# A change to a kernel

A Trainium2 kernel in Tile. Each change is traced through the code before it is run; then its result is given, and at the end why.

## The inputs

From the reference program:

~~~python
D_MODEL = 1024
BATCH = 1
SEQ = 256
DEPTH = 2
GRID_W = 64
CTX_LEN = 256
CHUNK = 128
EPS = 1e-6
ROPE_THETA = 10000.0
N_MOD = 9
A_WIDTH = D_MODEL // 2
A_GROUPS = 8
A_GROUP_DIM = A_WIDTH // A_GROUPS
ATT_HEADS = 8
ATT_KV_HEADS = 2
ATT_GROUP = ATT_HEADS // ATT_KV_HEADS
ATT_HEAD_DIM = (D_MODEL // 2) // ATT_HEADS
ATT_Q = ATT_HEADS * ATT_HEAD_DIM
ATT_KV = ATT_KV_HEADS * ATT_HEAD_DIM
EVEN_IN = 2 * A_WIDTH + ATT_Q + 2 * ATT_KV
EVEN_CAT = A_WIDTH + ATT_Q
ML_HEADS = 8
ML_QK_DIM = (D_MODEL // 2) // ML_HEADS
ML_V_DIM = D_MODEL // ML_HEADS
ML_QK = ML_HEADS * ML_QK_DIM
ML_V = ML_HEADS * ML_V_DIM
CONV_WIDTH = 3
ODD_IN = 2 * ML_QK + 2 * ML_V + 4 * ML_HEADS
FFN_HIDDEN = ((8 * D_MODEL // 3 + 127) // 128) * 128
N_EVEN = (DEPTH + 1) // 2
N_ODD = DEPTH // 2
kernel_name = "hybrid_gmlp_gqa_mlstm_dit_trunk"
_drawn_inputs = setup_inputs
def setup_inputs(seed: int = 0) -> dict:
    key = jax.random.key(seed)
    ks = jax.random.split(key, 24)
    def nrm(k, shape, scale=1.0):
        return jax.random.normal(k, shape, jnp.float32) * scale
    d, f = D_MODEL, FFN_HIDDEN
    gi = nrm(ks[18], (N_ODD, 2, ML_HEADS), 0.1)
    gf = jnp.linspace(3.0, 6.0, ML_HEADS, dtype=jnp.float32) + nrm(ks[19], (N_ODD, 2, ML_HEADS), 0.1)
    ml_gate_b = jnp.stack([gi[:, 0], gf[:, 0], gi[:, 1], gf[:, 1]], axis=1).reshape(N_ODD, 4 * ML_HEADS)
    return {
        "x": nrm(ks[0], (BATCH, SEQ, d)),
        "c": nrm(ks[1], (BATCH, d)),
        "ctx": nrm(ks[2], (BATCH, CTX_LEN, d)),
        "c_ctx": nrm(ks[3], (d,)),
        "mod_w": nrm(ks[4], (DEPTH, d, N_MOD * d), 0.5 * d ** -0.5),
        "mod_b": nrm(ks[5], (DEPTH, N_MOD * d), 0.1),
        "norm_g": 1.0 + nrm(ks[6], (DEPTH, 3, d), 0.1),
        "ffn_w13": nrm(ks[7], (DEPTH, 2, d, 2 * f), d ** -0.5),
        "ffn_w2": nrm(ks[8], (DEPTH, 2, f, d), f ** -0.5),
        "ab_w_in": nrm(ks[9], (N_EVEN, d, EVEN_IN), d ** -0.5),
        "ab_gate_norm_g": 1.0 + nrm(ks[10], (N_EVEN, A_WIDTH), 0.1),
        "ab_spatial_w": nrm(ks[11], (N_EVEN, A_GROUPS, CHUNK, CHUNK), CHUNK ** -0.5),
        "ab_spatial_b": 1.0 + nrm(ks[12], (N_EVEN, A_GROUPS, CHUNK), 0.1),
        "ab_q_norm_g": 1.0 + nrm(ks[13], (N_EVEN, ATT_HEAD_DIM), 0.1),
        "ab_k_norm_g": 1.0 + nrm(ks[14], (N_EVEN, ATT_HEAD_DIM), 0.1),
        "ab_w_out": nrm(ks[15], (N_EVEN, EVEN_CAT, d), EVEN_CAT ** -0.5),
        "ml_w_in": nrm(ks[16], (N_ODD, d, ODD_IN), d ** -0.5),
        "ml_conv_w": nrm(ks[17], (N_ODD, CONV_WIDTH, 2 * ML_QK), CONV_WIDTH ** -0.5),
        "ml_gate_b": ml_gate_b,
        "ml_out_norm_g": 1.0 + nrm(ks[20], (N_ODD, ML_V), 0.1),
        "ml_w_out": nrm(ks[21], (N_ODD, ML_V, d), ML_V ** -0.5),
        "final_norm_g": 1.0 + nrm(ks[22], (d,), 0.1),
    }
def setup_inputs(seed=0):
    import zlib
    import numpy as np
    out = dict(_drawn_inputs(seed))
    spreads = {}
    factors = {'ab_gate_norm_g': 3.298,
     'ab_spatial_b': 3.44,
     'ab_q_norm_g': 8.0,
     'ab_k_norm_g': 8.0,
     'ml_out_norm_g': 3.347}
    for name, (base, spread) in spreads.items():
        noise = np.random.default_rng([zlib.crc32(name.encode()), seed]).standard_normal(out[name].shape)
        drawn = base * np.exp(spread * noise) if base else spread * noise
        out[name] = jnp.asarray(drawn.astype(out[name].dtype))
    for name, factor in factors.items():
        out[name] = (out[name] * factor).astype(out[name].dtype)
    return out
~~~

## The kernel

This version passes the check below. Parts that the changes do not touch are left out, as marked.

~~~python
from contextlib import ExitStack
import concourse.bass as bass
import concourse.tile as tile
from concourse import mybir
from concourse.masks import make_identity
from concourse._compat import with_exitstack
F32 = mybir.dt.float32
F32R = mybir.dt.float32r
AF = mybir.ActivationFunctionType
ALU = mybir.AluOpType
AX = mybir.AxisListType
PSUM = bass.MemoryType.PSUM
P = 128
D = 1024
KD = D // P
T = 512
HT = 256
FH = 2816
KF = FH // P
# ... lines 20 to 32 stand in the diff
CHUNKS = ((0, 12), (12, 22))
MAXG = 12
POKES = (1, 3)
# ... lines 36 to 39 left out
def tile_trunk(
# ... lines 41 to 46 left out
    mod_w: bass.AP,
# ... lines 48 to 66 left out
):
# ... lines 68 to 72 left out
    const = ctx.enter_context(tc.tile_pool(name="const", bufs=1))
    zp = ctx.enter_context(tc.tile_pool(name="zp", bufs=1))
    rawp = ctx.enter_context(tc.tile_pool(name="rawp", bufs=4))
    whp = ctx.enter_context(tc.tile_pool(name="whp", bufs=NWH))
    tmp = ctx.enter_context(tc.tile_pool(name="tmp", bufs=2))
# ... lines 78 to 83 left out
    def wraw(src, k0, nk, c0, ncol, p=None):
        raw = (p or rawp).tile([P, 2048], F32, tag="raw", name="raw", bufs=7 if p else 4)
        v = raw[:, : nk * ncol].rearrange("p (k c) -> p k c", c=ncol)
        nc.sync.dma_start(
            out=v,
            in_=src[k0 * P : (k0 + nk) * P, c0 : c0 + ncol].rearrange("(k p) c -> p k c", p=P),
        )
        return v
# ... lines 92 to 99 left out
        pe.matmul(ps, ah, bh, start=start, stop=False)
        pe.matmul(ps, ah, bl, start=False, stop=False)
        pe.matmul(ps, al, bh, start=False, stop=stop)
# ... lines 103 to 118 left out
    xin = xstack.enter_context(tc.tile_pool(name="xin", bufs=4))
# ... lines 120 to 125 left out
    def load_mod(k):
        raw = xin.tile([P, KD, 2, P], F32, tag="raw", name="mod0", bufs=7)
        for v in range(2):
            nc.sync.dma_start(
                out=raw[:, :, v],
                in_=mod_w[0][:, v * D + k * P : v * D + (k + 1) * P].rearrange("(k p) c -> p k c", p=P),
            )
        return raw
# ... lines 134 to 143 left out
    brs = []
    for l in range(2):
        br = xin.tile([72, P], F32, tag="brows", name="brows", bufs=2)
# ... lines 147 to 154 stand in the diff
        act.activation(sq, xt, AF.Square, accum_out=stat[:, t : t + 1])
        for g in range(2):
            pt = bank("xT_ps")
# ... lines 158 to 164 left out
    def silu_c():
        ps = abank("c_ps")
        tr(ps[:, :16], crow, 16)
        act.activation(s_st[:, :, SOFF], ps[:, 0:8], AF.Silu)
        act.activation(s_st[:, :, SOFF + 1], ps[:, 8:16], AF.Silu)
    cols = const.tile([P, 84], F32, name="cols")
# ... lines 171 to 174 left out
    modb = const.tile([P, 2, 72], F32, name="modb")
    def columns():
        ps = abank("cols_ps")
# ... lines 178 to 182 left out
    modT = [const.tile([P, 72, 2], F32, name=f"modT{l}") for l in range(2)]
    def mod_round(k, raw):
        ps = abank("mod_ps")
        for i in range(4):
            for j in range(4):
# ... lines 188 to 194 stand in the diff
                    tile_position=(0, 32 * j),
                )
        return ps
    def mod_out(k, ps):
        sb = xin.tile([P, P], F32, tag="mod_sb", name="mod_sb", bufs=1)
        act.copy(sb, ps[:, :P])
        pt = abank("modT_ps")
        tr(pt[:, :P], sb)
        part = tmp.tile([P, 2, 2], F32, tag="mod_part", name="mod_part")
        pv = pt[:, :P].rearrange("p (k v c) -> p k v c", k=2, v=2)[:, :, :, 0:2]
# ... lines 205 to 249 stand in the diff
            tr(pt[:, v * P : (v + 1) * P], sb[:, v * P : (v + 1) * P])
        for v in range(nv):
            dve.tensor_tensor(
                modT[l][:, o, v].rearrange("p (i j) -> p i j", j=4),
                pt[:, v * P : (v + 1) * P].rearrange("p (j i) -> p i j", j=4)[:, :n],
# ... lines 255 to 287 stand in the diff
            modT[l][:, o].rearrange("p (m b) v -> p m b v", b=4),
            red.rearrange("p b (m v) -> p m b v", v=2),
# ... lines 290 to 320 stand in the diff
    def stats_from(acc, half):
        part, last = acc["sum"], acc["last"][half]
        st = abank("st_ps")
        for t in range(2):
            c0 = half * HT + t * P
            pe.matmul(st[:, t : t + 1], part[:, c0 : c0 + P], ones[:, 0:1], start=True, stop=False)
            pe.matmul(st[:, t : t + 1], last[:, t * P : (t + 1) * P], ones[:, 0:1], start=False, stop=True)
        return st[:, 0:2]
    pend = []
    def poke():
        if pend:
            pend.pop(0)()
    def settle():
        while pend:
            poke()
    def rstd(ssq):
        rs = tmp.tile([P, 2], F32, tag="rs", name="rs")
        rstd_of(rs, ssq, 1.0 / D)
        return rs
    def spread(rs):
        bc = abank("bc_ps")
        for t in range(2):
            dg = tmp.tile([P, P], F32, tag="diag", name="diag")
# ... lines 344 to 346 left out
    def norm_z(l, i, half, bc, A, ks, z):
        B = mvec(l, 3 * i)
        sl = slice(half * HT, (half + 1) * HT)
# ... lines 350 to 366 left out
    def norm_A(A, l, i, ks):
        n = ks.stop - ks.start
        nv = 1 if (l, 2 * (3 * i + 1)) >= LATROUND else 2
# ... lines 370 to 382 left out
        for half in range(2):
# ... lines 384 to 400 left out
            sq = tmp.tile([P, T], F32, tag="sil", name="sq", bufs=NSIL)
# ... lines 402 to 404 left out
            sq = tmp.tile([P, HT], F32, tag="sil", name="sqlast", bufs=NSIL)
            act.activation(sq[:, :n], hT[:, d, c0 : c0 + n], AF.Square)
            acc["last"][c0 // HT] = sq
    def new_acc():
        return {"sum": tmp.tile([P, T], F32, tag="acc", name="acc", bufs=1), "last": {}}
    class Next:
        def __init__(self, l, i, halves=2):
# ... lines 412 to 431 left out
        def half(self, acc, half):
# ... lines 433 to 445 left out
    class Final:
# ... lines 447 to 449 left out
        def feature(self, d):
            if self.hg is None:
# ... lines 452 to 454 left out
        def turn(self, hf):
# ... lines 456 to 460 left out
        def finish(self, acc):
            rs = rstd(stats_from(acc, 0))
            self.turn(1)
            for hf in range(2):
                for t in range(2):
                    o = self.ot[:, hf * 2 + t, :512]
                    if t == 0:
                        act.activation(o, self.ps[hf, t], AF.Copy, scale=rs[:, t : t + 1])
# ... lines 469 to 484 stand in the diff
                sil = tmp.tile([P, T], F32, tag="sil", name="sil", bufs=NSIL)
                act.activation(sil[:, :N], pg[:, :N], AF.Silu)
                dve.tensor_tensor(sil[:, :N], sil[:, :N], pu[:, :N], op=ALU.mult)
                act.copy(hh[:, f], sil[:, :N])
                dve.tensor_tensor(hl[:, f], sil[:, :N], hh[:, f].bitcast(F32), op=ALU.subtract)
            def hidden_raw(f, pg, pu):
                col = hp.tile([P, 2], F32, tag="col", name="col", bufs=2)
                gu = hp.tile([P, 2, HT], F32, tag="gu", name="gu", bufs=2)
                for n, ps in enumerate((pg, pu)):
                    dve.tensor_copy(col[:, n : n + 1], ps[:, HT : HT + 1])
                    dve.tensor_tensor(gu[:, n], ps[:, :HT], raw.bc, op=ALU.mult)
                sil = tmp.tile([P, T], F32, tag="sil", name="sil", bufs=NSIL)
                act.activation(sil[:, :HT], gu[:, 0], AF.Silu, bias=col[:, 0:1])
                dve.scalar_tensor_tensor(sil[:, :HT], gu[:, 1], col[:, 1:2], sil[:, :HT], op0=ALU.add, op1=ALU.mult)
                act.copy(hh[:, f], sil[:, :HT])
                dve.tensor_tensor(hl[:, f], sil[:, :HT], hh[:, f].bitcast(F32), op=ALU.subtract)
            for cc in range(KF // 2):
                if cc == 0 and first is not None:
                    for j in range(2):
                        hidden(j, first[0][2 * j], first[0][2 * j + 1])
                    continue
                if cc == 1 and first is not None:
# ... lines 507 to 511 left out
                if cc == 0:
# ... lines 513 to 528 left out
                    for n, (c0, c1) in enumerate(parts):
# ... lines 530 to 532 left out
                        if n == len(parts) - 1:
                            settle()
                        for a, k in order:
                            if a == 0 and k in POKES:
                                poke()
                            mm3(
                                pss[a][:, c0:c1], ws[a][0][:, k], ws[a][1][:, k],
                                z[0][:, k, c0:c1], z[1][:, k, c0:c1], k == 0, k == KD - 1,
# ... lines 541 to 543 left out
                else:
                    for j in range(2):
                        if cc == 1 and j == 0 and first is not None:
                            continue
                        pss = []
                        for r in (rg, ru):
                            wh, wl = wsplit(r[:, :, j * P : (j + 1) * P], KD, P)
                            ps = abank("ps") if raw is not None and cc == 1 else bank()
                            for k in range(KD):
# ... lines 553 to 559 stand in the diff
                last = dp == KD // 2 - 1
                for half, (c0, c1) in enumerate([(0, HT), (HT, T)] if last and N == T else [(0, N)]):
                    pss = [bank() for _ in range(2)]
                    for k0, nk in ((0, 8), (8, 7), (15, 7)):
                        if final is not None and last and k0 == 15:
                            final.turn(0)
                        r = wraw(w2[l, i], k0, nk, dp * 256, 256)
                        for j in range(2):
                            wh, wl = wsplit(r[:, :, j * P : (j + 1) * P], nk, P)
                            for k in range(nk):
                                kk = k0 + k
                                if half == 1 and j == 0 and kk in (2, 6):
                                    poke()
                                mm3(
# ... lines 574 to 584 stand in the diff
                            final.feature(dp * 2 + j)
                    if last and nxt is not None:
# ... lines 587 to 603 stand in the diff
            lat, ctx = slice(0, HT), slice(HT, T)
            lo4, hi4 = slice(0, 4), slice(4, 8)
            B = {"B11": (lo4, lat), "B21": (hi4, lat), "B22": (hi4, ctx), "T1": (lo4, ctx)}
            mov = {n: (z[0][:, ks, ts], z[1][:, ks, ts]) for n, (ks, ts) in B.items()}
            for n in ("T2", "T3", "T4"):
                mov[n] = tuple(hp.tile([P, 4, HT], F32R, name=f"{n}{p}") for p in "hl")
# ... lines 610 to 613 left out
            def z_sum(t, n, ts):
                for m, ks in enumerate((lo4, hi4)):
                    dve.tensor_tensor(t[:, 4 * m : 4 * m + 4], z[0][:, ks, ts].bitcast(F32), z[1][:, ks, ts].bitcast(F32), op=ALU.add)
            def z_tile(name):
                zf[name] = rawp.tile([P, KD, HT], F32, tag="raw", name=name, bufs=4)
                return zf[name]
            def combos():
# ... lines 621 to 624 left out
                dve.tensor_tensor(b22, b22, b11, op=ALU.add)
# ... lines 626 to 637 left out
            def src(cc, u, kh):
                c0 = (1 - u) * FH + cc * 256
                return W[kh * 512 : (kh + 1) * 512, c0 : c0 + 256].rearrange("(k p) c -> p k c", p=P)
            def half_tile(t, n):
                return t[:, n * 1024 : (n + 1) * 1024].rearrange("p (k c) -> p k c", c=256)
            class Pair:
                def __init__(self, cc):
                    self.cc = cc
                    self.w = {}
                    r = rawp.tile([P, 2048], F32, tag="raw", name="rsum", bufs=4)
                    self.raw = {"S3": half_tile(r, 0), "S1": half_tile(r, 1)}
# ... lines 649 to 655 stand in the diff
                def split(self, n):
                    raw = self.raw
                    if n == "S1":
                        dve.tensor_tensor(raw["S1"], raw["S1"], raw["g2"], op=ALU.add)
                    if n == "S2":
                        dve.tensor_tensor(raw["S3"], raw["a1"], raw["S1"], op=ALU.add)
                        dve.tensor_tensor(raw["a1"], raw["S3"], raw["g2"], op=ALU.add)
                    if n == "S4":
                        dve.tensor_tensor(raw["a1"], raw["a1"], raw["a2"], op=ALU.add)
                    self.w[n] = wsplit(raw["a1" if n in ("S2", "S4") else n], 4, 256)
            def product(ps, w, m, fresh):
                wh, wl = w
                mh, ml = mov[m]
                for j in range(2):
                    cs = slice(j * P, (j + 1) * P)
                    o = ps[:, j * HT : (j + 1) * HT]
                    for k in range(4):
                        for n, (a, b) in enumerate(((wh, mh), (wh, ml), (wl, mh))):
                            pe.matmul(
# ... lines 675 to 679 left out
                                skip_group_check=True,
                            )
            def store(f, n, h, ts):
                h3 = h.rearrange("p (j t) -> p j t", j=n)
# ... lines 684 to 698 stand in the diff
                def plain_up():
                    product(a, w["a2"], "B21", True)
# ... lines 701 to 703 left out
                    d = abank("pd")
                    product(d, w["S4"], "B22", True)
# ... lines 706 to 712 stand in the diff
                    nx.plain()
                if early:
                    pr.split("S3")
# ... lines 716 to 722 stand in the diff
                elif not early:
                    plain_up()
                dve.tensor_tensor(u3, u3, c, op=ALU.add)
                act.activation(u3, u3, AF.Silu, scale=-1.0)
                if not early:
                    pr.split("S4")
                product(b, w["g2"], "T4", False)
                sl = tmp.tile([P, T], F32, tag="sil", name="sl", bufs=NSIL)
                act.activation(sl, b, AF.Silu, scale=-1.0)
                if nx:
                    nx.split("a2")
                dve.tensor_tensor(s1, s1, a, op=ALU.add)
                if early:
                    dve.tensor_tensor(u2, u2, d, op=ALU.add)
                else:
                    product(c, w["S4"], "B22", False)
                dve.tensor_tensor(s1, s1, sl, op=ALU.mult)
                store(f, 2, s1, lat)
                if nx:
                    nx.split("S2")
                dve.tensor_tensor(u2, u2, c, op=ALU.add)
                dve.tensor_tensor(u2, u2, u3, op=ALU.mult)
                store(f, 2, u2, ctx)
            def hidden(f, pg, pu):
                sil = sil_tile("sil")
# ... lines 748 to 761 left out
            if first is not None:
# ... lines 763 to 765 left out
                cc = 2
                for n, ts in (("zlat", lat), ("zctx", ctx)):
                    z_sum(z_tile(n), n, ts)
                pr = Pair(cc)
# ... lines 770 to 775 left out
            else:
# ... lines 777 to 779 left out
                cc = 1
                z_sum(z_tile("zlat"), "zlat", lat)
                zctx[0] = z_tile("zctx")
                pr = Pair(cc)
                for n, ts in enumerate((lat, ctx)):
# ... lines 785 to 787 left out
                    if n == 1:
# ... lines 789 to 791 left out
                        pr.plain()
# ... lines 793 to 796 left out
                for n in ("a1", "a2", "S2", "S4"):
                    pr.split(n)
# ... lines 799 to 802 left out
            gate = tmp.tile([P, KD, 2], F32, tag="gate", name="gate")
            for ch, (f0, f1) in enumerate(CHUNKS):
                open_pair(pr)
                while cc * 2 < f1:
                    nx = Pair(cc + 1) if (cc + 1) * 2 < f1 else None
                    pair_products(pr, nx, cc * 2 - f0, ahead.pop())
                    ahead.append(False)
                    pr = nx
# ... lines 811 to 826 stand in the diff
                                "(k p) c -> p k c", p=P
                            ),
                        )
                        return wsplit(v, n, 256)
                    pss = [bank() for _ in range(2)]
                    kept = {}
                    for half, ts in enumerate((lat, ctx) if last else (slice(0, T),)):
                        for k0, n in blocks:
                            if k0 not in kept:
                                kept[k0] = load_block(k0, n)
                            wh, wl = kept[k0]
                            for j in range(2):
                                cs = slice(j * P, (j + 1) * P)
                                for k in range(n):
                                    kk = k0 + k
                                    if half == 1 and j == 0 and kk in (2, 6):
                                        poke()
                                    mm3(
# ... lines 845 to 860 stand in the diff
                        if ch == 0 and dp == 0:
                            late.append(finish)
                        else:
                            finish()
# ... lines 865 to 870 stand in the diff
    def fm_weights(src, c0):
        r = wraw(src, 0, KD, c0, 256)
        return [wsplit(r[:, :, j * P : (j + 1) * P], KD, P) for j in range(2)]
    def fm_body(ws, z, N, consume, between=None):
        for j in range(2):
            wh, wl = ws[j]
            ps = bank()
            for k in range(KD):
                mm3(ps[:, :N], wh[:, k], wl[:, k], z[0][:, k, :N], z[1][:, k, :N], k == 0, k == KD - 1)
                if k == 3 and N == T:
                    yield
                if k == 3 and between is not None:
                    between()
            consume(j, ps[:, :N])
            yield
    def tm_weights(src, c0):
        r = wraw(src, 0, KD, c0, 256)
        return [wsplit(r[:, 4 * s : 4 * s + 4, :], 4, 256) for s in range(2)]
    def tm_tile(ws, t, z, consume, between=None):
        ps = bank()
        o = ps[:, :256]
        sl = slice(t * P, (t + 1) * P)
# ... lines 893 to 907 left out
        for n, (_, body) in enumerate(chunks):
# ... lines 909 to 912 left out
    def out_proj(load, korder, zh, zl, N, gate, nxt):
        acc = new_acc()
# ... lines 915 to 947 left out
    def even_mixer(l, z, em, nxt):
# ... lines 949 to 1014 left out
        def k_transpose(t):
# ... lines 1016 to 1018 left out
            sl = slice(t * P, (t + 1) * P)
# ... lines 1020 to 1051 left out
        for n, _ in enumerate(tm_body(wkv, z, use_kv)):
# ... lines 1053 to 1066 left out
            wr = tmp.tile([P, T], F32, tag="sil", name="wr", bufs=NSIL).rearrange("p (g s) -> p g s", g=4)
# ... lines 1068 to 1075 left out
            w = tmp.tile([P, T], F32, tag="sil", name="gl", bufs=NSIL)[:, :n]
# ... lines 1077 to 1110 left out
            at = tmp.tile([P, T], F32, tag="sil", name="at", bufs=NSIL)
# ... lines 1112 to 1136 left out
        def att_score(n):
# ... lines 1138 to 1155 left out
            for w in range(2):
                dve.tensor_reduce(mx[:, w : w + 1], scs[w][:, :nk], axis=AX.X, op=ALU.max)
                rq = rsq[:, t, 4 * w + p : 4 * w + p + 1]
                dve.scalar_tensor_tensor(mx[:, w : w + 1], mx[:, w : w + 1], -1.0, rq, op0=ALU.mult, op1=ALU.mult)
                pr = em.tile([P, 512], F32, tag="pr", name="pr", bufs=4)
# ... lines 1161 to 1179 left out
        def att_value(n):
# ... lines 1181 to 1194 left out
            if p == 3:
                pv3 = pv.rearrange("p (i t) -> p i t", i=4)
                sl = slice(t * P, (t + 1) * P)
                act.copy(cath[:, 4:8, sl], pv3)
                dve.tensor_tensor(catl[:, 4:8, sl], pv3, cath[:, 4:8, sl].bitcast(F32), op=ALU.subtract)
        g = gmlp()
        next(g, None)
        k_transpose(2)
        next(g, None)
        k_transpose(3)
        att_score(0)
        next(g, None)
        att_score(1)
        def wout(dp):
            raw = rawp.tile([P, 2048], F32, tag="raw", name="raw")
            v = raw.rearrange("p (k c) -> p k c", c=256)
            cs = slice(dp * 256, (dp + 1) * 256)
            nc.sync.dma_start(out=v[:, 0:4], in_=ab_w_out[0, 0:512, cs].rearrange("(k p) c -> p k c", p=P))
            for w in range(2):
                nc.sync.dma_start(
                    out=v[64 * w : 64 * w + 64, 4:8],
# ... lines 1216 to 1227 stand in the diff
                if og_ is None:
                    og_ = out_proj(wout, [0, 1, 4, 5, 6, 7, 2, 3], cath, catl, T, mvec(l, 5), nxt)
                next(og_)
# ... lines 1231 to 1233 left out
        att_value(15)
        for _ in og_:
            pass
# ... lines 1237 to 1242 stand in the diff
            act.activation(y[:, :N], ps, AF.Copy, scale=convw[:, 1, j : j + 1])
            y3 = y[:, :N].rearrange("p (s t) -> p s t", t=HT)
            p3 = ps.rearrange("p (s t) -> p s t", t=HT)
            dve.scalar_tensor_tensor(
                y3[:, :, 1:HT], p3[:, :, 0 : HT - 1], convw[:, 0, j : j + 1], y3[:, :, 1:HT], op0=ALU.mult, op1=ALU.add
            )
            dve.scalar_tensor_tensor(
                y3[:, :, 0 : HT - 1], p3[:, :, 1:HT], convw[:, 2, j : j + 1], y3[:, :, 0 : HT - 1], op0=ALU.mult, op1=ALU.add
            )
            act.activation(dst, y[:, :N], AF.Silu)
        qT = om.tile([P, 4, HT], F32, name="qT")
        wq = [fm_weights(W, cq * 256) for cq in range(2)]
        for cq in range(2):
            for _ in fm_body(wq[cq], z, HT, lambda j, ps: conv_silu(cq * 2 + j, ps, HT, qT[:, cq * 2 + j]), poke):
# ... lines 1257 to 1259 left out
        gw = rawp.tile([P, 2048], F32, tag="raw", name="gw")
# ... lines 1261 to 1264 left out
        for gi, r0 in ((0, 0), (2, 32), (1, 64), (3, 96)):
# ... lines 1266 to 1280 left out
        for q in range(2):
            qr = slice(64 * q, 64 * q + 64)
            dve.tensor_copy(selh[qr], ident[qr, qr])
            for d in range(2):
                c0 = 64 * q + 32 * d
# ... lines 1286 to 1301 left out
        LI = om.tile([64, T], F32, tag="gt", name="LI", bufs=7)
# ... lines 1303 to 1319 left out
        cc = LI
        dve.tensor_tensor(cc, LI, bcum, op=ALU.subtract)
# ... lines 1322 to 1410 left out
        def states(p):
# ... lines 1412 to 1415 left out
            for n in range(3):
                for d in range(2):
                    t = seq[d][n]
                    c0 = 64 + 32 * d + 2 * p
# ... lines 1420 to 1461 left out
        def weights(h):
            p, w = h // 2, h % 2
            hp = slice(64 * w, 64 * w + 64)
# ... lines 1465 to 1490 left out
        def combine(h):
            p, w = h // 2, h % 2
            hp = slice(64 * w, 64 * w + 64)
            hs = om.tile([P, 2, ML_V], F32, tag="hs", name="hs", bufs=3)
            ss = om.tile([P, 2], F32, tag="ss", name="ss", bufs=3)
            for t in range(2):
# ... lines 1497 to 1512 left out
                dve.scalar_tensor_tensor(hs[:, t], nd3[:, 1, 0:ML_V], dn[:, 1:2], hs[:, t], op0=ALU.mult, op1=ALU.add)
# ... lines 1514 to 1528 left out
        ran = [0]
        def run(n):
            for _ in range(n):
# ... lines 1532 to 1538 stand in the diff
        run(4)
        states(0)
        weights(0)
        run(4)
        og_ = out_proj(lambda dp: wraw(ml_w_out[0], 0, KD, dp * 256, 256), list(range(KD)), rh, rl, HT, mvec(l, 5), nxt)
        for h in range(8):
# ... lines 1545 to 1553 left out
            for _ in range(OUT_STEPS.get(h, 0)):
                next(og_)
            if h > 0:
                readout(h - 1)
        for _ in range(OUT_STEPS[8]):
            next(og_)
        readout(7)
        for _ in og_:
# ... lines 1562 to 1578 left out
    wraws = [rawp.tile([P, 2048], F32, tag="raw", name="raw0", bufs=4).rearrange("p (k c) -> p k c", c=256) for _ in wcol]
    first = [bank() for _ in range(4)] + [abank() for _ in range(2)]
# ... lines 1581 to 1596 left out
    def mod_part(k):
# ... lines 1598 to 1605 left out
        for half in range(2):
            norm_z(0, 0, half, bcs[half], A, range(k, k + 1), z)
# ... lines 1608 to 1619 left out
            step(a, kk)
    for i in (2, 3):
        load_w(i, slice(0, KD), slice(P, 256))
# ... lines 1623 to 1644 stand in the diff
        odd_mixer(1, z, om, nxt)
    ffn(1, 1, nxt.z, HT, [(0, HT)], None, raw=nxt, final=Final())
ML_V = 128
def _rope_tables():
    import numpy as np
    axis = HD // 2
    inv = (10000.0 ** (-np.arange(0, axis, 2, dtype=np.float32) / np.float32(axis))).astype(np.float32)
# ... lines 1652 to 1655 left out
    tab[:, 0] = np.concatenate([np.cos(ar), np.cos(ar), np.cos(ac), np.cos(ac)], axis=1)
    tab[:, 1] = np.concatenate([-np.sin(ar), np.sin(ar), -np.sin(ac), np.sin(ac)], axis=1)
    return tab
_INS = [
    "x", "c", "ctx", "c_ctx", "mod_w", "mod_b", "norm_g", "ffn_w13", "ffn_w2",
# ... lines 1661 to 1684 left out
~~~

## The check

Each version is built for the chip and then run in the instruction-level simulator with its race detector on. The run must end, and the outputs must be finite and agree with the reference within bounds. A version can fail by a data race, a semaphore race, a deadlock, NaN or inf, wrong values, a read of memory that it has not written, or a refusal by the build. The simulator fills memory that was never written with NaN and refuses most reads of bytes that still belong to an earlier tile. Tile gives a tile its slot at its first write; tiles of one tag take their slots in the order in which the code first writes them, while other ready work may be reordered; a deadlock over slots is found when the kernel is built. The race detector takes semaphore waits and drains, with what follows from them, as order. Queue order serves between TensorE's matmuls and transposes, except in the row-tile case below; on another engine it does not order a compute instruction's write after an earlier compute instruction's read, whatever the distance. It also counts as data races, when nothing orders them, two engines on one PSUM bank and 32-partition quadrant, reads included; two matmuls from different row tiles of one tiling mode into one bank and quadrant; and two Pool instructions in which different Q7 cores both read or both write the same 16 partitions, the cores being counted from each operand's start partition. A wait on an engine's compute instruction covers its earlier compute instructions. Most reads of SBUF or PSUM bytes last written under another tensor's name are refused, padding included.

## Change 1, to the kernel above

~~~diff
--- before.py
+++ after.py
@@ -20,13 +20,18 @@
 EPS = 1e-6
 HD = 64
 LEAD = 60
-GROUPED = 400
-FILL = ((2.6, 2.2), (2.6, 2.2), (2.6, 2.2))
-GROUPS = (((6, 12), (16, 18)), ((0, 4), (6, 10), (10, 12), (12, 16), (16, 18)))
+GROUPS = (((6, 9),), ((0, 3), (6, 9), (12, 16), (16, 18)))
+DIRECT = (((0, (4, 5)), (0, (9,))), ((0, (16, 17)), (1, (3,))), ((1, (4, 5)), (1, (9,))))
+ONDVE = (((0, 6), (0, 7), (0, 8)), ((1, 0), (1, 1), (1, 2)), ((1, 6), (1, 7), (1, 8)))
+STEPS = (
+    ("D", "D", "D", "DV", "DVV", "VV", "VV", "V", "VVV", "VV", "VV", "VV", "V"),
+    ("V", "V", "V", "VV", "V", "VD", "V", "VD", "VD"),
+)
 LATROUND = (1, 10)
-MIXDIRECT = {4: (12, 13), 8: (14, 15)}
+MIXDIRECT = {1: (10, 11), 4: (12, 13), 7: (14, 15)}
+ODDDIRECT = (10, 14, 18)
 SOFF = 2
-FILLODD = range(13, 25)
+FILLODD = range(9, 33)
 NWH = 4
 NSIL = 3
 CHUNKS = ((0, 12), (12, 22))
@@ -147,8 +152,9 @@
         nc.sync.dma_start(out=br, in_=mod_b[l].rearrange("(r p) -> r p", p=P))
         brs.append(br)
     stat = const.tile([P, 4], F32, name="stat")
-    s_st = const.tile([P, KD, SOFF + 32], F32, name="s_st")
-    dve.memset(s_st, 0.0)
+    s_flat = const.tile([P, 4 * KD + 32], F32, name="s_st")
+    s_st = s_flat[:, : 4 * KD].rearrange("p (k c) -> p k c", c=4)
+    dve.memset(s_flat, 0.0)
     def token_tile(t):
         xt = xts[t]
         sq = xin.tile([P, D], F32, tag="raw", name="sq", bufs=7)
@@ -188,7 +194,7 @@
                 kh, v = j // 2, j % 2
                 pe.matmul(
                     ps[32 * j : 32 * (j + 1), :P],
-                    s_st[:, kh * 4 + i, SOFF:],
+                    s_flat[:, 4 * (kh * 4 + i) + SOFF : 4 * (kh * 4 + i) + SOFF + 32],
                     raw[:, kh * 4 + i, v, :],
                     start=(i == 0),
                     stop=(i == 3),
@@ -205,45 +211,53 @@
         bb = modb[:, 0, k : 2 * KD : KD].unsqueeze(2).to_broadcast([P, 2, 2])
         dve.tensor_tensor(part, pv[:, 0], bb, op=ALU.add)
         dve.tensor_tensor(modT[0][:, k : 2 * KD : KD, :], pv[:, 1], part, op=ALU.add)
-    filler = []
     group = {}
-    current = [None]
-    turn = [None]
     hidp = [None]
-    until = [(1, 17)]
-    def mod_round_dve(l, r, hp):
+    mraw, macc = [None], [None]
+    def mod_load(l, r, kh):
+        if mraw[0] is None:
+            return wraw(mod_w[l], 4 * kh, 4, r * 512, 512)
+        raw = mraw[0]().rearrange("p (k c) -> p k c", c=512)
+        nc.sync.dma_start(
+            out=raw,
+            in_=mod_w[l][512 * kh : 512 * (kh + 1), r * 512 : (r + 1) * 512].rearrange("(k p) c -> p k c", p=P),
+        )
+        return raw
+    def mod_round_dve(l, r):
         nv = 1 if (l, r) >= LATROUND else 2
-        acc = hp.tile([P, nv, 512], F32, tag="mod_acc", name="mod_acc", bufs=1)
+        r0, n = next((a, b - a) for a, b in GROUPS[l] if a <= r < b)
+        m = r - r0
+        acc = macc[0](m, nv)
         for kh in range(2):
-            raw = wraw(mod_w[l], 4 * kh, 4, r * 512, 512)
+            raw = mod_load(l, r, kh)
             for k in range(4):
                 for v in range(nv):
                     s1 = s_st[:, 4 * kh + k, SOFF + v : SOFF + v + 1]
                     if kh == 0 and k == 0:
-                        dve.tensor_scalar(acc[:, v], raw[:, k], s1, None, op0=ALU.mult)
+                        dve.tensor_scalar(acc[v], raw[:, k], s1, None, op0=ALU.mult)
                     else:
-                        dve.scalar_tensor_tensor(acc[:, v], raw[:, k], s1, acc[:, v], op0=ALU.mult, op1=ALU.add)
-                    if nv == 2 and v == 1 or nv == 1 and k % 2 == 1:
-                        yield
-        r0, n = next((a, b - a) for a, b in GROUPS[l] if a <= r < b)
-        m = r - r0
+                        dve.scalar_tensor_tensor(acc[v], raw[:, k], s1, acc[v], op0=ALU.mult, op1=ALU.add)
+                if nv == 2 or k % 2 == 1:
+                    yield
         if m == 0:
             group["ps"] = abank("mod_ps")
         ps = group["ps"]
-        with tc.high_priority(offset=GROUPED):
+        for v in range(nv):
             for j in range(4):
                 pe.matmul(
-                    ps[32 * j : 32 * (j + 1), : nv * P],
+                    ps[32 * j : 32 * (j + 1), v * P : (v + 1) * P],
                     onehot[:, MAXG - 1 - m : MAXG + 31 - m],
-                    acc[:, :, j * P : (j + 1) * P],
-                    start=(m == 0),
-                    stop=(m == n - 1),
+                    acc[v][:, j * P : (j + 1) * P],
+                    start=(m == 0 and v == 0),
+                    stop=(m == n - 1 and v == nv - 1),
                     tile_position=(0, 32 * j),
+                    skip_group_check=True,
                 )
         if m < n - 1:
             return
         sb = tmp.tile([P, T], F32, tag="sil", name="mod_sb2", bufs=NSIL)
         act.copy(sb[:, : nv * P], ps[:, : nv * P])
+        yield
         pt = abank("modT_ps")
         o = slice(4 * r0, 4 * (r0 + n))
         for v in range(nv):
@@ -255,33 +269,34 @@
                 modb[:, l, o].rearrange("p (i j) -> p i j", j=4),
                 op=ALU.add,
             )
-    def mod_direct(l, rounds):
+        ready.update((l, i) for i in range(r0, r0 + n))
+    def mod_direct(l, rounds, halves=1):
         n = len(rounds)
         ps = abank("mdir_ps")
         for m, r in enumerate(rounds):
-            raws = [wraw(mod_w[l], 4 * kh, 4, r * 512, 512) for kh in range(2)]
-            for i in range(2):
+            for kh in range(2):
+                raw = mod_load(l, r, kh)
                 for j in range(4):
-                    k = 2 * j + i
+                    c0 = 4 * (4 * kh + j) + SOFF - 2 * m
                     pe.matmul(
                         ps[32 * j : 32 * (j + 1), :],
-                        s_st[:, k, SOFF - 2 * m : SOFF + 32 - 2 * m],
-                        raws[k // 4][:, k % 4],
-                        start=(m == 0 and i == 0),
-                        stop=(m == n - 1 and i == 1),
+                        s_flat[:, c0 : c0 + 32],
+                        raw[:, j],
+                        start=(m == 0 and kh == 0),
+                        stop=(m == n - 1 and kh == 1),
                         tile_position=(0, 32 * j),
                     )
-        return lambda: direct_columns(l, rounds, ps)
-    def direct_columns(l, rounds, ps):
-        n = len(rounds)
+                if (halves == 2 or kh == 1) and (m < n - 1 or kh == 0):
+                    yield
         sb = tmp.tile([P, T], F32, tag="sil", name="mdir_sb", bufs=NSIL)
         act.copy(sb, ps)
+        yield
         pt = abank("mdirT_ps")
         for b in range(4):
             tr(pt[:, b * P : (b + 1) * P], sb[:, b * P : (b + 1) * P])
-        red = tmp.tile([P, 4, 4], F32, tag="mod_red", name="mod_red", bufs=1)
+        red = tmp.tile([P, 4, 4], F32, tag="mod_red", name="mod_red", bufs=1)[:, :, : 2 * n]
         dve.tensor_reduce(
-            red, pt.rearrange("p (b j c) -> p b c j", b=4, j=4)[:, :, :4], axis=AX.X, op=ALU.add
+            red, pt.rearrange("p (b j c) -> p b c j", b=4, j=4)[:, :, : 2 * n], axis=AX.X, op=ALU.add
         )
         o = slice(4 * rounds[0], 4 * (rounds[0] + n))
         dve.tensor_tensor(
@@ -290,31 +305,12 @@
             modb[:, l, o].rearrange("p (m b) -> p m b", b=4).unsqueeze(3).to_broadcast([P, n, 4, 2]),
             op=ALU.add,
         )
-    def fill(n=1, more=True):
-        for _ in range(n):
-            while True:
-                if current[0] is None:
-                    if not filler or filler[0] > until[0]:
-                        return
-                    turn[0] = filler.pop(0)
-                    current[0] = mod_round_dve(*turn[0], hidp[0])
-                with tc.high_priority(offset=LEAD):
-                    done = next(current[0], "end") == "end"
-                if done:
-                    current[0] = None
-                    if n == 1 and not more:
-                        return
-                    continue
-                break
+        ready.update((l, r) for r in rounds)
+    ready = {(0, r) for r in range(4)}
+    def made(l, v):
+        return {(l, 2 * v), (l, 2 * v + 1)} <= ready
     def mvec(l, v):
-        end = next((b for a, b in GROUPS[l] if a <= 2 * v + 1 < b), 0) - 1
-        if end < 0:
-            return modT[l][:, v * 8 : (v + 1) * 8, :]
-        while current[0] is not None or filler:
-            nxt_round = turn[0] if current[0] is not None else filler[0]
-            if nxt_round > (l, end):
-                break
-            fill(1)
+        assert made(l, v), (l, v)
         return modT[l][:, v * 8 : (v + 1) * 8, :]
     def new_z(n=T):
         return tuple(zp.tile([P, KD, T + 2], F32R, tag=tag, name=tag)[:, :, :n] for tag in ("zhi", "zlo"))
@@ -469,16 +465,13 @@
                     else:
                         dve.tensor_scalar(o, self.ps[hf, t], rs[:, t : t + 1], None, op0=ALU.mult)
                     nc.sync.dma_start(out=out[0, t * P : (t + 1) * P, hf * 512 : (hf + 1) * 512], in_=o)
-    def ffn(l, i, z, N, parts, nxt, fill13=0, fill2=0, first=None, raw=None, final=None):
+    def ffn(l, i, z, N, parts, nxt, first=None, raw=None, final=None):
         acc = new_acc()
-        nf = [0.0]
-        def tick(n):
-            nf[0] += n
-            while nf[0] >= 1.0:
-                nf[0] -= 1.0
-                fill(1)
+        work = (s for r in (16, 17) for s in mod_round_dve(l, r))
         with tc.tile_pool(name=f"hid{l}{i}", bufs=1) as hp:
             hidp[0] = hp
+            mraw[0] = lambda: hp.tile([P, 2048], F32, tag="mraw", name="mraw", bufs=1)
+            macc[0] = lambda m, nv: [hp.tile([P, T], F32, tag="mod_acc", name="mod_acc", bufs=2)]
             hh = hp.tile([P, KF, N], F32R, name="hh")
             hl = hp.tile([P, KF, N], F32R, name="hl")
             def hidden(f, pg, pu):
@@ -553,7 +546,8 @@
                                 mm3(ps[:, :N], wh[:, k], wl[:, k], z[0][:, k, :N], z[1][:, k, :N], k == 0, k == KD - 1)
                             pss.append(ps)
                         hidden(cc * 2 + j, *pss)
-                        tick(fill13)
+                        if cc > 1:
+                            next(work, None)
             gate = tmp.tile([P, KD, 2], F32, tag="gate", name="gate")
             dve.tensor_scalar(gate[:, :, 0:1], mvec(l, 2 + 6 * i)[:, :, 0:1], 0.5, None, op0=ALU.mult)
             for dp in range(KD // 2):
@@ -574,11 +568,6 @@
                                     pss[j][:, c0:c1], wh[:, k], wl[:, k],
                                     hh[:, kk, c0:c1], hl[:, kk, c0:c1], kk == 0, kk == KF - 1,
                                 )
-                        if not last:
-                            tick(fill2)
-                        elif half == 0 and k0 == 0:
-                            while current[0] is not None or (until[0] == (0, 11) and filler and filler[0] <= until[0]):
-                                fill(1, more=False)
                     for j in range(2):
                         resid(acc, dp * 2 + j, pss[j][:, c0:c1], c0, c1 - c0, gate)
                         if final is not None:
@@ -587,17 +576,26 @@
                         nxt.half(acc, half)
             if final is not None:
                 final.finish(acc)
-    def ffn512(l, i, z, nxt, rates, first=None, direct=None):
+    def ffn512(l, i, z, nxt, direct, ondve, first=None):
         acc = new_acc()
-        nf = [0.0]
         W = w13[l, i]
-        def tick(n):
-            nf[0] += n
-            while nf[0] >= 1.0:
-                nf[0] -= 1.0
-                fill(1)
+        work = {
+            "D": (s for g in direct for s in mod_direct(*g, halves=2)),
+            "V": (s for g in ondve for s in rounds_of(*g)),
+        }
+        def rounds_of(l, r):
+            yield from mod_round_dve(l, r)
+        def advance(steps):
+            for s in steps:
+                next(work[s], None)
         with tc.tile_pool(name=f"hid{l}{i}", bufs=1) as hp:
             hidp[0] = hp
+            mraw[0] = lambda: hp.tile([P, 2048], F32, tag="q", name="mraw", bufs=2)
+            def acc_tiles(m, nv):
+                if m % 2:
+                    return [tmp.tile([P, T], F32, tag="sil", name="mod_acc", bufs=NSIL) for _ in range(nv)]
+                return [hp.tile([P, T], F32, tag="sl", name="mod_acc", bufs=2) for _ in range(nv)]
+            macc[0] = acc_tiles
             nh = max(b - a for a, b in CHUNKS)
             hh = hp.tile([P, nh, T], F32R, name="hh")
             hl = hp.tile([P, nh, T], F32R, name="hl")
@@ -649,7 +647,7 @@
                     nc.sync.dma_start(out=self.raw["S1"], in_=src(cc, 1, 0))
                 def plain(self):
                     r = rawp.tile([P, 2048], F32, tag="raw", name="rpl", bufs=4)
-                    t = hp.tile([P, 1024], F32, tag="a2", name="ra2", bufs=2)
+                    t = self.t = hp.tile([P, 2048], F32, tag="q", name="rq", bufs=2)
                     self.raw["a1"], self.raw["g2"], self.raw["a2"] = half_tile(r, 0), half_tile(r, 1), half_tile(t, 0)
                     for n, at in (("a1", (0, 0)), ("g2", (1, 1)), ("a2", (0, 1))):
                         nc.sync.dma_start(out=self.raw[n], in_=src(self.cc, *at))
@@ -684,15 +682,14 @@
                 act.copy(hh[:, f : f + n, ts], h3)
                 dve.tensor_tensor(hl[:, f : f + n, ts], h3, hh[:, f : f + n, ts].bitcast(F32), op=ALU.subtract)
             def sil_tile(name):
-                return hp.tile([P, T], F32, tag="sl", name=name, bufs=4)
-            def snap(ps, name):
-                s = sil_tile(name)
+                return hp.tile([P, T], F32, tag="sl", name=name, bufs=2)
+            def snap(ps, s):
                 act.copy(s, ps)
                 return s
             def open_pair(pr):
                 pr.b = bank("pb")
                 product(pr.b, pr.w["a1"], "B11", True)
-                pr.s1 = snap(pr.b, "s1")
+                pr.s1 = snap(pr.b, pr.t[:, 1024:1536])
             def pair_products(pr, nx, f, early):
                 b, w, s1 = pr.b, pr.w, pr.s1
                 a, c = bank("pa"), abank("pc")
@@ -706,7 +703,7 @@
                 else:
                     pr.split("S1")
                 product(b, w["S2"], "T2", False)
-                u2 = snap(b, "u2")
+                u2 = snap(b, pr.t[:, 1536:2048])
                 pr.split("S1" if early else "S3")
                 product(c, w["S1"], "T1", True)
                 if nx:
@@ -716,7 +713,7 @@
                 if nx:
                     nx.split("a1")
                 product(b, w["S3"], "T3", False)
-                u3 = snap(b, "u3")
+                u3 = snap(b, sil_tile("u3"))
                 pr.split("g2")
                 if nx:
                     open_pair(nx)
@@ -811,16 +808,17 @@
                     cc += 1
                 nk = f1 - f0
                 blocks = [(k, min(4, nk - k)) for k in range(0, nk, 4)]
-                late = []
+                late, spare = [], []
+                todo = iter(STEPS[ch])
                 for dp in range(KD // 2):
-                    if dp == 1 and ch == 0 and direct is not None:
-                        late.insert(0, mod_direct(l, direct))
                     if dp == 3 and ch == 0:
                         pr = Pair(cc)
                     last = ch == len(CHUNKS) - 1 and dp == KD // 2 - 1
                     def load_block(k0, n):
-                        r = rawp.tile([P, 2048], F32, tag="raw", name="raw2", bufs=4)[:, : n * 256]
-                        v = r.rearrange("p (k c) -> p k c", c=256)
+                        if not spare:
+                            t = rawp.tile([P, 2048], F32, tag="raw", name="raw2", bufs=4)
+                            spare.extend([half_tile(t, 1), half_tile(t, 0)])
+                        v = spare.pop()[:, :n]
                         nc.sync.dma_start(
                             out=v,
                             in_=w2[l, i][(f0 + k0) * P : (f0 + k0 + n) * P, dp * 256 : (dp + 1) * 256].rearrange(
@@ -845,16 +843,11 @@
                                         pss[j][:, ts], wh[:, k, cs], wl[:, k, cs],
                                         hh[:, kk, ts], hl[:, kk, ts], kk == 0, kk == nk - 1,
                                     )
-                            if ch == 0 and dp == 1 and k0 == 0:
-                                if len(late) > 1:
-                                    late.pop(0)()
+                            if half == 0:
+                                advance(next(todo, ""))
+                            if late and made(l, 2 + 6 * i):
                                 dve.tensor_scalar(gate, mvec(l, 2 + 6 * i), 0.5, None, op0=ALU.mult)
-                                late.pop(0)()
-                            if not last:
-                                tick(rates[ch] * n / 4)
-                            elif half == 0 and k0 == 0:
-                                while current[0] is not None or (until[0] == (0, 11) and filler and filler[0] <= until[0]):
-                                    fill(1, more=False)
+                                late.pop()()
                         def finish(dp=dp, pss=pss, ts=ts, ch=ch):
                             for j in range(2):
                                 resid(acc if ch else None, dp * 2 + j, pss[j][:, ts], ts.start, ts.stop - ts.start, gate)
@@ -865,6 +858,7 @@
                         if last:
                             nxt.half(acc, half)
                 if ch == 0:
+                    advance(next(todo, ""))
                     pr.plain()
                     for n in ("a1", "a2", "S2"):
                         pr.split(n)
@@ -1216,12 +1210,14 @@
                     in_=ab_w_out[0, 512 + 256 * w : 768 + 256 * w, cs].rearrange("(k p) c -> p k c", p=64),
                 )
             return v
-        og_ = None
+        mraw[0] = None
+        og_ = rounds = None
         for n in range(16):
             if n in MIXDIRECT:
-                columns_of = mod_direct(0, MIXDIRECT[n])
-            elif n - 1 in MIXDIRECT:
-                columns_of()
+                rounds = mod_direct(0, MIXDIRECT[n])
+            if rounds is not None:
+                with tc.high_priority(offset=LEAD):
+                    next(rounds, None)
             if n + 2 < 16:
                 att_score(n + 2)
             if next(g, "end") == "end":
@@ -1237,6 +1233,10 @@
     def odd_mixer(l, z, om, nxt):
         W = ml_w_in[0]
         hidp[0] = om
+        mraw[0] = None
+        macc[0] = lambda m, nv: [om.tile([P, 512], F32, tag="mod_acc", name="mod_acc", bufs=1)]
+        work = (s for r in range(12, 16) for s in mod_round_dve(l, r))
+        direct = mod_direct(l, (10, 11))
         VW = ML_V + 2
         def conv_silu(j, ps, N, dst):
             y = om.tile([P, T], F32, tag="gt", name="cy", bufs=7)
@@ -1532,7 +1532,10 @@
                 next(g, None)
                 ran[0] += 1
                 if ran[0] in FILLODD:
-                    fill(1)
+                    with tc.high_priority(offset=LEAD):
+                        next(work, None)
+                if ran[0] in ODDDIRECT:
+                    next(direct, None)
         run(8)
         run(4)
         columns()
@@ -1623,22 +1626,18 @@
     first = (first, wraws[2:])
     xstack.close()
     HALVES = [(0, HT), (HT, T)]
-    filler.extend([(0, r) for r in range(6, 12)] + [(0, 16), (0, 17)] + [(1, r) for r in range(18) if r not in (4, 5)])
     nxt = Next(0, 1)
-    until[0] = (0, 11)
-    ffn512(0, 0, z, nxt, FILL[0], first=first, direct=(4, 5))
+    ffn512(0, 0, z, nxt, DIRECT[0], ONDVE[0], first=first)
     z = nxt.z
     nxt = Next(0, 2)
     with tc.tile_pool(name="em", bufs=1) as em:
         even_mixer(0, z, em, nxt)
     z = nxt.z
     nxt = Next(1, 0)
-    until[0] = (1, 17)
-    ffn512(0, 1, z, nxt, FILL[1])
+    ffn512(0, 1, z, nxt, DIRECT[1], ONDVE[1])
     z = nxt.z
     nxt = Next(1, 1)
-    until[0] = (1, 17)
-    ffn512(1, 0, z, nxt, FILL[2], direct=(4, 5))
+    ffn512(1, 0, z, nxt, DIRECT[2], ONDVE[2])
     z = nxt.z
     nxt = Next(1, 2, 1)
     with tc.tile_pool(name="om", bufs=1) as om:
~~~

### Trace

1. Hunks in order.
 - Constants: new `GROUPS`, `DIRECT`, `ONDVE`, `STEPS`, `MIXDIRECT`, `ODDDIRECT`, `FILLODD`.
 - `s_st` becomes a [P,8,4] view of `s_flat` [P,64]. `mod_round` takes 32 columns of `s_flat`.
 - The `filler` queue goes. `mod_load`, `mraw` and `macc` choose where weights and accumulators live.
 - `mod_round_dve` yields after each k. Its matmuls are split per v into one group bank.
 - `mod_direct` becomes a generator that holds a bank over yields.
 - `fill` goes; `ready`, `made` and an assert replace it.
 - `ffn`: tags "mraw" (1 slot) and "mod_acc" (2).
 - `ffn512`: `work`, `advance`, and tag "q" (2 slots) shared by `mraw` and the pair tile `rq`. Tag "sl" falls from 4 slots to 2 and is shared by `mod_acc` and `u3`. `s1` and `u2` move into `pr.t`.
 - w2 loads come as half tiles from `spare`; steps run after each block and once after chunk 0.
 - Mixers and the main sequence drive the new generators.

2. `s_flat`. The last slice of `mod_round` is k=7: columns 30 to 62 of 64, in bounds and zeroed by the memset. For k, output rows 0,1 receive columns 4k+2 and 4k+3, rows 2,3 the zero columns of the next k, and rows 4,5 other values. `mod_out` reads `0:2` only. In `mod_direct` with m=1, c0=4k: rows 0,1 meet zeros, rows 2,3 meet s, and rows 4,5 meet zeros. The reduction reads `: 2 * n`, n at most 2, so unwanted rows are never read.

3. `mod_direct` coverage: k=4*kh+j for kh 0,1 and j 0..3 covers 0..7 once, and the reduction adds the four j. Each j writes its own quadrant and starts it once. Do interleaved groups clear each other's bits? The Trainium skill's PSUM page limits a first matmul's clearing to its bank and quadrants, and each group has its own bank. In `mod_round_dve`, start only at m=0, v=0 means that v=1 finds its bits clear and overwrites; the columns are disjoint.

4. How many steps does `advance` run? `KD // 2` is 4 and chunk 0 has nk=12, so 3 blocks: 12 calls, plus one after the loop, 13 in all, equal to the entries of `STEPS[0]`. V letters there by entry: 0,0,0,1,2,2,2,1,3,2,2,2,1, a sum of 18. D letters: 5.

5. Where does V stand after 18? For (0,6) to (0,8) nv=2, because (0,r) is below `LATROUND`. `yield` stands in the k loop, so a round has 2*4=8 yields in that loop. `rounds_of` is only `yield from`, with no yield at the end of a round.
 - Nexts 1..8: round 6, m=0.
 - Next 9: round 6's matmuls, then straight into round 7, first k.
 - Next 16: round 7's last k.
 - Next 17: round 7's matmuls, then round 8: `acc = macc[0](2, 2)`, load of kh=0, k=0.
 - Next 18: round 8, k=1.
 So chunk 0 ends with round 8 a quarter done. Nexts 19 and 20 (k=2,3) and next 21, which loads kh=1, come from `STEPS[1]`, run by the w2 blocks of chunk 1, after all of its pairs.

6. Which slots does round 8 hold? m=2 is even, so `acc_tiles` returns `hp.tile([P, T], F32, tag="sl", name="mod_acc", bufs=2)` for v=0 and v=1. Both are first written at next 17, so both slots of "sl" are taken. They are last read by round 8's matmuls, at next 25, after kh=1.

7. Who wants "sl" in between? Chunk 1 starts `open_pair(pr)` and runs cc=6..10. Each `pair_products` does `u3 = snap(b, sil_tile("u3"))`, tag "sl", bufs=2. The u3 of cc=6 therefore waits for an accumulator to be released, thus for round 8's matmuls.

8. Could the scheduler run round 8 to its end early? Its DVE work for kh=0 depends only on a loaded tile and could move ahead. The kh=1 weights come from `hp.tile([P, 2048], F32, tag="q", name="mraw", bufs=2)`, first written at next 21. Tiles of one tag are first written in code order, so this mraw comes after every `rq` tile of chunk 1: `rq` of cc=6 (from `pr.plain()` at chunk 0's end) and of cc=7..10 (from `nx.plain()`).

9. Can those go through without u3? `rq` of cc=6 takes one slot; that of cc=7 takes the one left by mraw kh=0. `rq` of cc=8 needs `rq` of cc=6 released, which holds u2 until `dve.tensor_tensor(u2, u2, u3, op=ALU.mult)` and the store after it. That multiply needs u3 of cc=6. The cycle closes: u3(6) waits for mod_acc, mod_acc for mraw kh=1, that mraw for rq(8), rq(8) for rq(6), and rq(6) for u3(6). No priority breaks it, since the slot order per tag is fixed. In fact cc=6's u3 can get no slot on any schedule.

10. D beside it: (4,5) yields 4 times, so the fifth next finishes it and opens (0,(9,)) in a fresh bank, held through chunk 1's pairs along with the V group's bank. The `abank` slot count is left out, so nothing is concluded from this; the cycle in step 9 does not need it.

11. Does an assert fire earlier? `ready.update` for (4,5) comes in the fifth D, at entry 4, inside dp=1; `late` waits on `made(l, 2 + 6 * i)`, so `mvec(0, 2)` passes. Rounds 6 to 8 end at next 26 of 28 and (9,) at D next 7 of 8, both inside `STEPS[1]`. The assert does not stop these, and the build goes on to scheduling.

12. w2 half tiles: a `spare` tile gives halves 0 and 1 in turn; n is at most 4, so 1024 columns suffice. `u2` and `s1` lie at 1024..2048 of `pr.t`, apart from `a2` at 0..1024. No overlap there.

13. Weighing: numerics and bounds close in steps 2, 3 and 12. The slot cycle in the first `ffn512` is certain on every schedule and would be met when the kernel is built. The same counts hold for the other two calls, whose V rounds also have nv=2. The forecast is a deadlock over slots of "sl" and "q".

Verdict before the run: it deadlocks (chance of passing: 5 in 100).

### Result

The version deadlocked.

~~~text
DeadlockException: Deadlock detected!
Tile rq_2598 (needed by I-2601, InstDMACopy from kernel.py::653) is waiting for a slot of tag 'q' of pool 'hid00' (bufs=2); all of that tag's slots are held by rq_2241, rq_2372.
Tile u3_2404 (needed by I-2405, InstTensorCopy from kernel.py::687) is waiting for a slot of tag 'sl' of pool 'hid00' (bufs=2); all of that tag's slots are held by mod_acc_2228, mod_acc_2229.
Tile rsum_2963 (needed by I-2964, InstDMACopy from kernel.py::647) is waiting for a slot of tag 'raw' of pool 'rawp' (bufs=4); all of that tag's slots are held by rpl_2597, rpl_2823, rsum_2511, rsum_2737.
If the tiles on a line above must be live at the same time, raise bufs= for their tag or give some of them another tag.
  line 1680, in kernel: with _tile.TileContext(nc) as tc:
~~~

## Trying a fix

Steps 5 to 9 found it: `mod_acc_2228` and `mod_acc_2229` are round 8's two "sl" slots, taken at next 17, so `u3_2404` waits, then `rq_2598`. The missing pause between rounds must end chunk 0 after round 7; step 10's early (9,) is the same slip.

~~~diff
--- before.py
+++ after.py
@@ -581,9 +581,10 @@
         W = w13[l, i]
         work = {
-            "D": (s for g in direct for s in mod_direct(*g, halves=2)),
-            "V": (s for g in ondve for s in rounds_of(*g)),
+            "D": (s for g in direct for s in rounds_of(mod_direct(*g, halves=2))),
+            "V": (s for g in ondve for s in rounds_of(mod_round_dve(*g))),
         }
-        def rounds_of(l, r):
-            yield from mod_round_dve(l, r)
+        def rounds_of(steps):
+            yield from steps
+            yield
         def advance(steps):
             for s in steps:
~~~

V now takes 9, 9 and 10 nexts: 18 in `STEPS[0]` end rounds 6 and 7, 10 in `STEPS[1]` run round 8 after every u3. D takes 5 and 3, matching 5 and 3. Both finish before the last `dp`, so the asserts hold. The V group's bank still stays open through chunk 1's pairs; the left-out bank counts, and later faults never reached by this build, are the remaining risk. Chance of passing: 85 in 100.

The patched version passed the check.

The run confirms that the pause cures the cycle for the check; the patched version was not run on a chip. The pause in the D work was not tested alone: the code shows the same missing pause there, but neither the message, which names no bank, nor the run shows that it could stop the build. It gives up starting rounds 8 and (9,) in chunk 0, ahead of chunk 1's pairs; slots and tags stay as the change set them.

## Why change 1 failed

The deciding rule is that tiles of one tag are first written in code order, so a later tile cannot overtake to free a slot; it comes from the check's text. Before the change, `mod_acc` had a tag of its own, "sl" had 4 slots and "a2" was not shared with the weights of these rounds, so the accumulators of an unfinished round held no slot that a pair's tiles needed. Its weights did share the tag "raw" with the pairs.

On a chip. The build stops while the instructions are being ordered, so no program exists and nothing reaches a chip.

The trace in hindsight. The forecast was right, and by the real cause; steps 5 to 9 decided it.

Recounted: 18 V and 5 D letters in `STEPS[0]`, 10 and 3 in `STEPS[1]`, 28 and 8 in all. Step 1's "yields after each k" holds only for nv=2: by `if nv == 2 or k % 2 == 1`, a round with nv=1 yields after every second k, as before the change.

Step 10 concluded nothing from the left-out `abank` slots. The patched version opens (9,) only after chunk 1's pairs, so its run does not settle that doubt. The extension in step 13 to the other two calls was not reached in the failing version; in the patched version all three calls pass.

To carry over. When generator steps that take pool slots are handed out by a table, count the yields per round, including the exit without one, and check which tiles are still live when the next phase first asks for the same tags, and whether their last use needs a tile that is first written only after that phase.
